# A change to a kernel

A Trainium2 kernel in raw Bass. Each change is traced through the code before it is run; then its result is given, and at the end why.

## The inputs

From the reference program:

~~~python
D_MODEL = 1024
BATCH = 1
SEQ = 512
DEPTH = 2
CTX_LEN = 256
GRID_W = 64
POOL_WINDOWS = (2, 4, 8, 16)
POOL_GROUPS = len(POOL_WINDOWS)
POOL_GROUP_DIM = D_MODEL // 8
POOL_DIM = POOL_GROUPS * POOL_GROUP_DIM
MLA_HEADS = 8
QK_NOPE = 64
QK_ROPE = 32
V_DIM = 64
Q_LORA = D_MODEL // 4
KV_LORA = D_MODEL // 8
QK_DIM = QK_NOPE + QK_ROPE
KV_OFF = POOL_DIM + Q_LORA
MIX_IN = POOL_DIM + Q_LORA + KV_LORA + QK_ROPE
MIX_OUT = POOL_DIM + MLA_HEADS * V_DIM
ROPE_THETA = 10000.0
Q_BLOCK = 128
CONV_WIDTH = 31
N_EXPERTS = 16
EXPERT_FF = D_MODEL
CAPACITY_FACTOR = 2
EPS = 1e-6
N_EVEN = (DEPTH + 1) // 2
N_ODD = DEPTH // 2
kernel_name = "hybrid_pool_mla_conformer_ecmoe_dit"
_drawn_inputs = setup_inputs
def setup_inputs(seed: int = 0) -> dict:
    key = jax.random.key(seed)
    ks = jax.random.split(key, 32)
    nrm = lambda k, shape, s: jax.random.normal(k, shape, jnp.float32) * s
    D, L = D_MODEL, DEPTH
    return {
        "x": nrm(ks[0], (BATCH, SEQ, D), 1.0),
        "c": nrm(ks[1], (BATCH, D), 1.0),
        "ctx": nrm(ks[2], (BATCH, CTX_LEN, D), 1.0),
        "c_ctx": nrm(ks[3], (D,), 1.0),
        "ada_w": nrm(ks[4], (L, D, 6 * D), 0.5 * D ** -0.5),
        "ada_b": nrm(ks[5], (L, 6 * D), 0.02),
        "norm1_g": 1.0 + nrm(ks[6], (L, D), 0.02),
        "norm2_g": 1.0 + nrm(ks[7], (L, D), 0.02),
        "mix_w_in": nrm(ks[8], (N_EVEN, D, MIX_IN), D ** -0.5),
        "pool_w": nrm(ks[9], (N_EVEN, POOL_GROUPS, POOL_GROUP_DIM, POOL_GROUP_DIM), POOL_GROUP_DIM ** -0.5),
        "pool_scale": 1.0 + nrm(ks[10], (N_EVEN, POOL_DIM), 0.1),
        "q_norm_g": 1.0 + nrm(ks[11], (N_EVEN, Q_LORA), 0.02),
        "kv_norm_g": 1.0 + nrm(ks[12], (N_EVEN, KV_LORA), 0.02),
        "w_uq": nrm(ks[13], (N_EVEN, Q_LORA, MLA_HEADS * QK_DIM), Q_LORA ** -0.5),
        "w_ukv": nrm(ks[14], (N_EVEN, KV_LORA, MLA_HEADS * (QK_NOPE + V_DIM)), KV_LORA ** -0.5),
        "mix_w_out": nrm(ks[15], (N_EVEN, MIX_OUT, D), MIX_OUT ** -0.5),
        "conv_w_pw1": nrm(ks[16], (N_ODD, D, 2 * D), D ** -0.5),
        "conv_b_pw1": nrm(ks[17], (N_ODD, 2 * D), 0.02),
        "conv_w_dw": nrm(ks[18], (N_ODD, CONV_WIDTH, D), CONV_WIDTH ** -0.5),
        "conv_b_dw": nrm(ks[19], (N_ODD, D), 0.02),
        "conv_ln_g": 1.0 + nrm(ks[20], (N_ODD, D), 0.02),
        "conv_ln_b": nrm(ks[21], (N_ODD, D), 0.02),
        "conv_w_pw2": nrm(ks[22], (N_ODD, D, D), D ** -0.5),
        "conv_b_pw2": nrm(ks[23], (N_ODD, D), 0.02),
        "router_w": nrm(ks[24], (L, D, N_EXPERTS), D ** -0.5),
        "exp_wg": nrm(ks[25], (L, N_EXPERTS, D, EXPERT_FF), D ** -0.5),
        "exp_wu": nrm(ks[26], (L, N_EXPERTS, D, EXPERT_FF), D ** -0.5),
        "exp_wd": nrm(ks[27], (L, N_EXPERTS, EXPERT_FF, D), EXPERT_FF ** -0.5),
        "final_g": 1.0 + nrm(ks[28], (D,), 0.02),
    }
def setup_inputs(seed=0):
    import zlib
    import numpy as np
    out = dict(_drawn_inputs(seed))
    spreads = {}
    factors = {'ctx': 6.266,
     'c_ctx': 2.984,
     'norm1_g': 8.0,
     'norm2_g': 6.322,
     'q_norm_g': 8.0,
     'kv_norm_g': 8.0,
     'conv_b_pw1': 28.027,
     'conv_b_dw': 26.583,
     'conv_ln_g': 37.239,
     'conv_ln_b': 53.746,
     'conv_b_pw2': 28.82,
     'final_g': 7.479}
    for name, (base, spread) in spreads.items():
        noise = np.random.default_rng([zlib.crc32(name.encode()), seed]).standard_normal(out[name].shape)
        drawn = base * np.exp(spread * noise) if base else spread * noise
        out[name] = __import__('jax').numpy.asarray(drawn.astype(out[name].dtype))
    for name, factor in factors.items():
        out[name] = (out[name] * factor).astype(out[name].dtype)
    return out
~~~

## The kernel

This version passes the check below. Parts that the changes do not touch are left out, as marked.

~~~python
import concourse.bass as bass
import numpy as np
from concourse import mybir
from contextlib import ExitStack
D = 1024
N = 512
NCTX = 256
T = N // 128
CT = NCTX // 128
KT = T + CT
K8 = D // 128
HEADS = 8
# ... lines 13 to 15 left out
QK = NOPE + ROPE
# ... lines 17 to 19 left out
SECTIONS = 12
EARLY = 4
# ... lines 22 to 25 left out
MIX_IN = POOL + LAT
LROW = QL + KVL + 2 * ROPE
CONVW = 31
HALO = CONVW // 2
EXPERTS = 16
PAIRS = EXPERTS // 2
CAP = 2 * N // EXPERTS
# ... lines 33 to 41 left out
LAT_ORDER = [4, 5, 0, 1, 2, 3]
# ... lines 43 to 62 left out
def conv_tables():
# ... lines 64 to 69 left out
        last = np.cos(angle * ((at[:, None] * nyquist) % 128))
        return even, odd, last
    def packed(at):
        even, odd, last = waves(at)
        return even, np.where(freq == 0, last, odd)
    tab = np.zeros((128, TAB_WORDS))
    for i, (w, t) in enumerate(WINDOW_PARTS):
        first, size = WINDOWS[w]
        at = t * 128 + np.arange(128) - (first - HALO)
# ... lines 79 to 106 left out
MID_SUMMED = {(kind, (t + at[0], at[1]) if kind == "inv" else (t, at[0])): (t, k0, k1)
              for t in (1, 2) for kind, at, k0, k1 in MID_TERMS}
MID_SUMMED.update({("pwg", (0, 0)): (0, 0, 1), ("pwa", (0, 0)): (0, 1, 3), ("pwg", (0, 1)): (0, 3, 5), ("pwa", (0, 1)): (0, 5, 8)})
HOLE_SUMMED = {("hT", (0, 1)): (0, 2)}
HOLE_SUMMED.update({(kind, (t, 1)): (3 * t - 1, 3 * t + 2) for kind in ("mix", "pw2") for t in (1, 2)})
def product_and_route(kind):
    first = "V" if kind == "pw2" else "S"
    o = [(kind, (0, 0), "V"), (kind, (0, 1), "V")]
    if kind == "mix":
        o += conditioning(3)
    for t in range(1, T):
# ... lines 118 to 132 stand in the diff
    def pair(kind, i):
        return [(kind, (i, 0), "V"), (kind, (i, 1), "V")]
    def turn(t):
        return [("h1T", (t, 0), "V"), ("h1T", (t, 1), "S")]
    def swish(w):
        return [("lnT", (w, 0), "S"), ("lnT", (w, 1), "S")]
    def glu(t, n):
        return ("pwg", (t, n), "V"), ("pwa", (t, n), "V")
    spec = [("spec", (i,), "S") for i in range(3)]
# ... lines 142 to 163 left out
def place(layer, kind, *args):
    return PLACES[(layer == 1, kind, args)]
def banks():
    out, owner = {}, {}
    def take(n, bank):
# ... lines 169 to 190 left out
def drains(engine, through):
    return sum(e == engine for _, _, e in ITEMS[:through + 1])
# ... lines 193 to 208 left out
GRANULE = {name: g for g, name in enumerate(ORDER)}
G_MIXIN, G_MIXOUT, G_PW1, G_PW2 = (GRANULE[(name, 0)] for name in ("mixin", "mixout", "pw1", "pw2"))
# ... lines 211 to 228 left out
        self.eng, self.sem, self.n = eng, sem, 0
# ... lines 230 to 233 left out
def build(nc, x_in, c_in, ctx_in, cctx_in, ada_w, ada_b, norm1_g, norm2_g, mix_w_in, pool_w, pool_scale,
# ... lines 235 to 239 left out
    AX = mybir.AxisListType
    stack = ExitStack()
    with stack:
        def sb(name, shape):
            return stack.enter_context(nc.sbuf_tensor(name, shape, fp32))
        def sem(name):
            return stack.enter_context(nc.semaphore(name))
# ... lines 247 to 249 left out
        hT = sb("hT", [128, K8, N])
        ident = sb("ident", [128, 128])[:, :]
# ... lines 252 to 277 left out
        ARENA = 11498
# ... lines 279 to 281 left out
            def cut(*shape):
                words = 1
                for s in shape:
                    words *= s
                v = arena[:, here[0]:here[0] + words]
                here[0] += words
                assert here[0] <= ARENA, here[0]
                if len(shape) == 2:
                    v = v.rearrange("p (a b) -> p a b", a=shape[0])
                if len(shape) == 3:
                    v = v.rearrange("p (a b c) -> p a b c", a=shape[0], b=shape[1])
                return v
            return cut
        cut = carver(0)
# ... lines 296 to 333 left out
        cut = carver(0)
# ... lines 335 to 339 left out
        token_iota = cut(N)
        spare_work = arena[:, hot.offset:hot.offset + SLOT_WORDS]
        assert token_iota.offset + N == hot.offset + SLOT_WORDS
# ... lines 343 to 358 stand in the diff
        far_best = cut(CAP)
        far_token = cut(CAP)
        take_far = cut(CAP)
        LISTS = 32 + EXPERTS
        assert take_far.offset + CAP <= hot.offset
        cut = carver(0)
# ... lines 365 to 379 left out
        best_at = stack.enter_context(nc.sbuf_tensor("best_at", [128, CAP], mybir.dt.uint32))
        token_at = stack.enter_context(nc.sbuf_tensor("token_at", [128, PAIRS], mybir.dt.uint32))
        gates = sb("gates", [128, CAP])
        token_row = sb("token_row", [128, CAP])
# ... lines 384 to 387 left out
        PS = stack.enter_context(nc.psum_tensor("PS", [128, 8, N], fp32))
        first_bias_in = sem("first_bias_in")
        edges_in, pads_set, pooled = map(sem, ("edges_in", "pads_set", "pooled"))
        pool_rows_in, router_in, early_sum, mix_sum, mid_sum, hole_sum = map(
            sem, ("pool_rows_in", "router_in", "early_sum", "mix_sum", "mid_sum", "hole_sum"))
        cond_in, consts_in, params_in, small_in, attn_w_in = map(
            sem, ("cond_in", "consts_in", "params_in", "small_in", "attn_w_in"))
        x_arrived = [sem(f"x_arrived{t}") for t in range(T)]
        ctx_arrived = [sem(f"ctx_arrived{t}") for t in range(CT)]
        modulated_v, modulated_s = sem("modulated_v"), sem("modulated_s")
        slot_in = [sem(f"slot_in{q}") for q in range(SLOTS)]
        spare_in = [sem(f"spare_in{i}") for i in range(5)]
        moe_used = sem("moe_used")
        ones_set, cond_ready, filled, drained_v, drained_s = map(
            sem, ("ones_set", "cond_ready", "filled", "drained_v", "drained_s"))
        drained = {"V": drained_v, "S": drained_s}
        v_chain, p_chain = sem("v_chain"), sem("p_chain")
        ssq_ready, rstd_ready, xn_ready = map(sem, ("ssq_ready", "rstd_ready", "xn_ready"))
        cols_ready, gates_saved, g1_in, g2_in = map(sem, ("cols_ready", "gates_saved", "g1_in", "g2_in"))
        late_filled, late_rows, late_turned, late_summed, late_added, section_summed = map(
            sem, ("late_filled", "late_rows", "late_turned", "late_summed", "late_added", "section_summed"))
        lat_ssq_ready, lat_rstd_ready = sem("lat_ssq_ready"), sem("lat_rstd_ready")
        q_staged, k_staged, v_staged, q_projected, k_projected, q_nope_done, k_nope_done, q_rope_done = map(
            sem, ("q_staged", "k_staged", "v_staged", "q_projected", "k_projected", "q_nope_done", "k_nope_done",
                  "q_rope_done"))
        max_step, scores_ready, bias_ready, exp_done, recip_done, exp_scaled, pT_ready, pT_drained, o_ready, o_done = map(
            sem, ("max_step", "scores_ready", "bias_ready", "exp_done", "recip_done", "exp_scaled", "pT_ready",
# ... lines 415 to 420 stand in the diff
            sem, ("iota_set", "hot_built", "xs_filled", "xs_drained_v", "xs_drained_s"))
        first_xs_v, first_xs_s, first_rows_used, last_half_done = map(
            sem, ("first_xs_v", "first_xs_s", "first_rows_used", "last_half_done"))
        rows_in = sem("rows_in")
        silu_done, act_done, aT_filled, aT_drained_v, aT_drained_s, y_done, scat_filled, scat_added = map(
            sem, ("silu_done", "act_done", "aT_filled", "aT_drained_v", "aT_drained_s", "y_done", "scat_filled",
                  "scat_added"))
        tables_in, sig_done, ln_stats_done, ln_rstd_done, ln_ready, bias_in, bias_added = map(
            sem, ("tables_in", "sig_done", "ln_stats_done", "ln_rstd_done", "ln_ready", "bias_in", "bias_added"))
        final_in, out_ready, out_done = sem("final_in"), sem("out_ready"), sem("out_done")
# ... lines 431 to 438 left out
        def half_column(rows, k):
            at = D // 2 * (k // 4)
            return rows[:, at + k % 4:at + D // 2:4]
        def slot(g):
            return ring[:, g % SLOTS, :]
        @block.sync
        def _(sp):
            for t in range(T):
                sp.dma_start(x[:, t, :], x_in[0, t * 128:(t + 1) * 128, :]).then_inc(x_arrived[t], 16)
                if t == 0:
                    sp.dma_start(ident, small_tab[:, 0:128]).then_inc(consts_in, 16)
# ... lines 450 to 469 left out
            def load(g, parts):
                if g >= SLOTS:
                    slot_free(g)
                for dst, src in parts:
                    sp.dma_start(dst, src).then_inc(slot_in[g % SLOTS], 16)
            def load_rows(g, section, b):
                l, at = divmod(section, SECTIONS // 2)
# ... lines 477 to 502 left out
            at = 0
# ... lines 504 to 531 left out
            def load_granule(l, j, q, dst, arrived):
                w = (exp_wg, exp_wu, exp_wd)[q // 4]
                src = w[l, :, :, :].rearrange("(g e) (h p i) n -> g p e h (i n)", e=2, h=2, i=4)
# ... lines 535 to 560 left out
            def load_split(l):
                g = GRANULE[(f"moe{l}", SPLIT)]
                rows = exp_split(l).rearrange("p (i n) -> p i n", i=4)
                to = slot(g).rearrange("p (i n) -> p i n", i=4)
# ... lines 565 to 599 left out
            for i in range(1, LATE):
                l, at = divmod(EARLY + i, SECTIONS // 2)
                for b in range(2):
                    sp.wait_ge(late_filled, 2 * i + b - 1)
                    sp.dma_start(late_slot(b), ada_blocks(l)[at, b, :, :, :])\
                      .then_inc(slot_in[(G_LATE + b) % SLOTS], 16)
            for h in range(2):
                g = G_MIXOUT + h
                load(g, [(slot(g).rearrange("p (k n) -> p k n", k=K8),
                          mix_w_out[0, :, h * N:(h + 1) * N].rearrange("(k p) n -> p k n", p=128))])
# ... lines 610 to 615 stand in the diff
            for h in range(2):
# ... lines 617 to 627 stand in the diff
                sp.dma_start(slot(G_MID + b).rearrange("p (k n) -> p k n", k=4), rows[b, :, :, at:at + D])\
                  .then_inc(slot_in[(G_MID + b) % SLOTS], 16)
            for b in range(2):
                slot_free(G_MID + b)
# ... lines 632 to 655 left out
        def _(pe):
            def wait_granule(g):
                pe.wait_ge(slot_in[g % SLOTS], arrivals(g))
            def transpose(o, i, rows=128):
                return nc.tensor.transpose(o, i, ident[0:rows, 0:rows])
            def drained_through(n, engines="VS"):
                for e in engines:
                    if drains(e, n):
                        pe.wait_ge(drained[e], drains(e, n))
# ... lines 665 to 717 left out
            def keep_warm(count):
                for _ in range(count):
                    nc.tensor.matmul(PS[:, 7, :], ones[:, :], x[:, 0, 0:N], start=True, stop=True)
            def fill(n):
# ... lines 722 to 759 left out
                elif kind == "zpool":
                    g = args[0]
                    wait_granule(G_MIXIN + 1)
                    for k in range(4, K8):
                        if g == T - 1:
                            pe.wait_ge((modulated_v, modulated_s)[k % 2], k // 2 + 1)
                        at = (k - 4) * MIX_IN + g * 128
# ... lines 767 to 777 left out
                elif kind == "latT":
# ... lines 779 to 782 left out
                    row = lat[:, LAT_ORDER.index(t) % 2, :]
# ... lines 784 to 793 left out
                elif kind == "value":
                    kt = args[0]
                    drained_through(place(0, "latT", kt - CT if kt >= CT else T + kt), "S")
# ... lines 797 to 804 left out
                elif kind in ("hT", "h1T"):
                    t, half = args
                    if kind == "hT":
                        pe.wait_ge(drained_v, drains("V", place(l, "pw2" if l else "mix", t, half)))
# ... lines 809 to 813 left out
                elif kind == "shift":
                    pe.wait_ge(shift_ready, 1 + l)
                    last = nc.tensor.matmul(B[:, 0:EXPERTS], ones[:, :], shift_sums[:, :], start=True, stop=True)
                elif kind == "score":
                    t = args[0]
                    for k in range(K8):
                        if k % 4 == 0:
                            turned = place(l, "hT", t, k // 4)
                            pe.wait_ge(drained[ITEMS[turned][2]], drains(ITEMS[turned][2], turned))
                        last = nc.tensor.matmul(B[32 * (k % 4):32 * (k % 4) + 32, 0:128], router[:, k, :],
                                                hT[:, k, t * 128:(t + 1) * 128], start=k < 4, stop=k >= 4)
                elif kind == "logit":
                    t = args[0]
# ... lines 827 to 844 stand in the diff
                    for h in range(2):
                        last = nc.tensor.matmul(B[FREQS * h:FREQS * (h + 1), :],
                                                tab[0:CONVW, TAB_SPEC + FREQS * i:TAB_SPEC + FREQS * (i + 1)],
                                                dw_rows[0:CONVW, h * N:(h + 1) * N], start=True, stop=True)
                elif kind in ("pwg", "pwa"):
                    t, c = args
                    drained_through(place(1, "h1T", t, 1))
                    g = G_PW1 + 2 * c + (kind == "pwa")
                    wait_granule(g)
                    w = slot(g).rearrange("p (k c) -> p k c", k=K8)
                    for k in range(K8):
                        last = nc.tensor.matmul(B, hT[:, k, t * 128:(t + 1) * 128], w[:, k, :],
                                                start=k == 0, stop=k == K8 - 1)
                elif kind == "fwd":
                    w, p = args
                    tiles = window_tiles(w)
                    pe.wait_ge(drained_v, drains("V", place(1, "pwa", tiles[-1], 1)))
# ... lines 862 to 866 left out
                elif kind == "inv":
                    w, h = args
                    if h == 0:
                        pe.wait_ge(drained_v, drains("V", place(1, "fwd", w, 1)))
                        beside, other = bank_of(n + 1)
                        pe.wait_ge(drained[ITEMS[other][2]], drains(ITEMS[other][2], other))
# ... lines 873 to 899 left out
            S = [PS[:, 2 * b:2 * b + 2, :].rearrange("p a b -> p (a b)") for b in range(2)]
# ... lines 901 to 918 left out
            def score(h, odd, qt):
# ... lines 920 to 1103 left out
            def pair(l, j):
# ... lines 1105 to 1131 left out
                if last_pair:
                    for i in range(2 * T):
                        if l == 0 and i == 6:
                            fill(IN_L1)
                            fill(IN_L1 + 1)
                        scatter_part(g, i)
# ... lines 1138 to 1144 stand in the diff
            drained_through(IN_L1 - 1)
            mixture(0)
            for n in range(IN_L1 + 2, len(ITEMS)):
                if ITEMS[n][0] == "score" and ITEMS[n][1][0] < T - 1:
# ... lines 1149 to 1153 left out
        def _(act_e):
            sc = nc.scalar
            def kept_tile(t):
                return PS[:, 2 * t - 4:2 * t - 2, :].rearrange("p a b -> p (a b)")
            def square(m, source, junk):
                sc.activation(junk, source, ACT.Square, accum_out=ssq[:, m:m + 1]).then_inc(ssq_ready, 1)
# ... lines 1160 to 1167 left out
            def drain(n):
# ... lines 1169 to 1171 left out
                if engine == "S":
                    act_e.wait_ge(filled, n + 1)
                    if drains("S", n - 1):
                        act_e.wait_ge(drained_s, drains("S", n - 1))
                if kind == "zlat":
                    t = args[0]
                    act_e.wait_ge(filled, n + 1)
# ... lines 1179 to 1181 left out
                    if t < T:
                        sc.activation(lat_junk[:, 0:QL], B[:, 0:QL], ACT.Square, accum_out=lat_ssq[:, t, 0:1])
                        off = QL
                    sc.activation(lat_junk2, B[:, off:off + KVL], ACT.Square, accum_out=lat_ssq[:, t, 1:2])\
                      .then_inc(lat_ssq_ready, 1)
                    return
                if kind in ("mix", "pw2") and args[1] == 1:
                    t = args[0]
                    act_e.wait_ge(drained_v, drains("V", n))
                    m = NORM[("n2", l)] + t
                    if t >= 2:
                        act_e.wait_ge(xn_saved[t % 2], 8 * T * l + 16)
                    square(m, x[:, t, :], xn[:, t % 2, :])
                    return
# ... lines 1196 to 1202 stand in the diff
                if kind == "pwg":
                    t, c = args
                    act_e.wait_ge(drained_v, drains("V", n))
                    sig = ada_rows[:, c, :]
                    sc.activation(sig, sig, ACT.Sigmoid).then_inc(sig_done, 1)
                    return
                if (kind, args) in (("sel", (2, 1)), ("sel", (MIDDLE[0], 1)), ("sel", (HOLES[1], 1))):
                    act_e.wait_ge(drained_v, drains("V", n))
                    save_gate(*{2: (0, 2), MIDDLE[0]: (1, 2), HOLES[1]: (1, 5)}[args[0]])
                    return
                if kind == "sel" and args[0] == 0:
                    half = args[1]
                    act_e.wait_ge(drained_v, drains("V", n))
                    act_e.wait_ge(drained_s, drains("S", n))
# ... lines 1217 to 1242 left out
                elif kind == "latT":
# ... lines 1244 to 1249 left out
                    at = (t - T if t >= T else CT + t) * 128
                    sc.activation(kvT[:, at:at + 128], B[:, 256:384], ACT.Copy, scale=kvg[:, 0:1])
                    last = sc.activation(kT[64:128, at:at + 128], B[0:64, 384:512], ACT.Copy)
                elif kind == "poolw":
                    last = sc.activation(catT[:, args[0], :], B, ACT.Copy, scale=pscale[:, args[0]:args[0] + 1])
                elif kind == "value":
                    last = sc.activation(values[:, args[0], :], B, ACT.Copy)
                elif kind in ("hT", "h1T"):
                    t, half = args
                    if kind == "hT":
                        last = sc.activation(hT[:, 4 * half:4 * half + 4, t * 128:(t + 1) * 128],
                                             B.rearrange("p (k n) -> p k n", k=4), ACT.Copy)
                    else:
                        act_e.wait_ge(cols_ready, 1)
                        for i in range(4):
                            k = 4 * half + i
# ... lines 1266 to 1273 stand in the diff
                    last = sc.activation(spectra[:, args[0], :], B, ACT.Copy)
                elif kind == "lnT":
                    w, i = args
                    first, size = WINDOWS[w]
                    for q in range(4):
                        k = 4 * i + q
                        last = sc.activation(hT[:, k, first:first + size], B[:, 128 * q:128 * q + size], ACT.Silu,
                                             bias=lnb[:, k:k + 1], scale=lng[:, k:k + 1])
                last.then_inc(drained_s, 1)
# ... lines 1283 to 1296 left out
            S = [PS[:, 2 * b:2 * b + 2, :].rearrange("p a b -> p (a b)") for b in range(2)]
            def queries(h):
# ... lines 1299 to 1301 left out
                sc.activation(qT[0:NOPE, :], PS[0:NOPE, 7, :], ACT.Copy).then_inc(q_nope_done, 1)
# ... lines 1303 to 1352 left out
            def gathered(l, g):
                act_e.wait_ge(xs_filled, g * 2 + 2)
                bank = 5 if isinstance(g, int) and g == PAIRS * l else 1
                for i in range(4):
                    k = 4 + i
                    last = sc.activation(xsT[:, k, :], PS[:, bank, i * 128:(i + 1) * 128], ACT.Identity,
                                         bias=cols[:, l, 3, 0, k:k + 1], scale=amp[:, l, 1, 0, k:k + 1])
# ... lines 1360 to 1393 left out
        def _(dve):
            v = nc.vector
            chain = Chain(dve, v_chain)
            def normalise(m, dst, src):
                dve.wait_ge(rstd_ready, m + 1)
                v.tensor_scalar(dst, src, rstd[:, m:m + 1], None, ALU.mult).then_inc(xn_ready, 1)
# ... lines 1400 to 1415 left out
            def residual(l, t, half, B):
                if t == 0 and half == 0:
                    dve.wait_ge(g1_in, 16 * (l + 1))
                chain(v.tensor_tensor(B, B, g1_row[:, half * N:(half + 1) * N], ALU.mult))
                if l:
                    dve.wait_ge(bias_added, t + 1)
                v.tensor_tensor(x[:, t, half * N:(half + 1) * N], x[:, t, half * N:(half + 1) * N], B, ALU.add)\
                 .then_inc(drained_v, 1)
            def fold_router(l):
                dve.wait_ge(router_in, 32 * (l + 1))
                r = router[:, :, 0:EXPERTS]
                chain(v.tensor_tensor(shift_parts[:, :, :], r, cols[:, l, 3, 0, :].unsqueeze(2).to_broadcast([128, K8, EXPERTS]),
                                      ALU.mult))
# ... lines 1429 to 1438 stand in the diff
                    if r == rounds - 3:
                        v.tensor_copy(ranked_mark[:, :], minus_half[:, :]).then_inc(ranked, 1)
                    rest = left[r % 2][0:LISTS, :]
                    if r < rounds - 1:
# ... lines 1443 to 1463 stand in the diff
            def summed_terms(rows, granule, done, base, k0, k1):
                for k in range(k0, k1):
                    g = GRANULE[granule] + k // 4
                    if k % 4 == 0:
                        dve.wait_ge(slot_in[g % SLOTS], arrivals(g))
                    w = slot(g)[:, k % 4 * D:(k % 4 + 1) * D]
                    if k == 0:
                        v.tensor_scalar(rows, w, cond[:, k, 0:1], None, ALU.mult).then_inc(done, 1)
                    else:
                        dve.wait_ge(done, base + k)
                        v.scalar_tensor_tensor(rows, w, cond[:, k, 0:1], rows, ALU.mult, ALU.add).then_inc(done, 1)
            def hole_terms(l, k0, k1):
                summed_terms(g2_row[:, :], ("hole", 2 * l), hole_sum, K8 * l, k0, k1)
            def early_terms(k0, k1):
                if k0 == 0:
                    dve.wait_ge(cond_ready, 2)
                    dve.wait_ge(filled, place(0, "sel", 0, 1) + 1)
# ... lines 1481 to 1485 left out
            def middle_terms(i, k0, k1):
                if i and k0 == 0:
                    dve.wait_ge(filled, place(1, "sel", MIDDLE[i - 1], 1) + 1)
                for k in range(k0, k1):
# ... lines 1490 to 1493 left out
                    if k == 0:
                        v.tensor_scalar(g2_row[:, :], w, cond[:, k, 0:1], None, ALU.mult).then_inc(mid_sum, 1)
# ... lines 1496 to 1499 left out
            def window_means(g):
# ... lines 1501 to 1509 left out
                while step < width:
                    length -= step
                    to = partial[:, (step.bit_length() + 1) % 2, 0:length]
# ... lines 1513 to 1519 left out
                v.scalar_tensor_tensor(diffT[:, g, :], sums, 1.0 / width, u[:, 8:8 + N], ALU.mult, ALU.subtract)                 .then_inc(pooled, 1)
            def first_section(n, s, half, B):
                ks = slice(4 * half, 4 * half + 4)
                if s == 1:
                    dve.wait_ge(first_bias_in, 16 * 3)
                    section_sum(s, half, B).then_inc(drained_v, 1)
# ... lines 1526 to 1529 left out
                v.scalar_tensor_tensor(amp[:, 0, 0, :, ks], cols[:, 0, 1, :, ks], 1.0,
                                       ng[:, 0, 0, ks].unsqueeze(1).to_broadcast([128, 2, 4]), ALU.add, ALU.mult)\
                 .then_inc(drained_v, 1)
                dve.wait_ge(drained_v, drains("V", n))
                for k in (4 * half, 4 * half + 2):
                    v.tensor_scalar(hT[:, k, :], hT[:, k, :], amp[:, 0, 0, 0, k:k + 1], cols[:, 0, 0, 0, k:k + 1],
                                    ALU.mult, ALU.add).then_inc(modulated_v, 1)
# ... lines 1537 to 1540 left out
                for k in (0, 1, 4, 5):
                    v.tensor_scalar(hcT[:, k, :], hcT[:, k, :], amp[:, 0, 0, 1, k:k + 1], cols[:, 0, 0, 1, k:k + 1],
                                    ALU.mult, ALU.add).then_inc(modulated_v, 1)
            def drain(n):
                l = int(n >= IN_L1)
                kind, args, engine = ITEMS[n]
                B = PS[:, bank_of(n)[0], :]
                if engine != "V":
                    return
                dve.wait_ge(filled, n + 1)
                if n:
                    dve.wait_ge(drained_v, drains("V", n - 1))
                if kind == "params":
                    last = v.tensor_copy(vecT[:, :], B[:, 0:VEC_ROWS])
                elif kind == "sel":
                    s, half = args
                    if s < 2:
                        first_section(n, s, half, B)
                        return
                    if half == 0:
                        section_total(s, 0, B).then_inc(drained_v, 1)
                        return
                    chain(section_total(s, 1, B))
                    if s == 2:
                        dve.wait_ge(small_in, 16 * 13)
                    section_bias(s, 1).then_inc(drained_v, 1)
                    dve.wait_ge(drained_v, drains("V", n))
# ... lines 1568 to 1578 left out
                elif kind == "zlat":
                    t = args[0]
                    seq = LAT_ORDER.index(t)
                    row = lat[:, seq % 2, :]
                    dve.wait_ge(lat_rstd_ready, seq + 1)
                    if seq >= 2:
                        dve.wait_ge(filled, place(0, "latT", LAT_ORDER[seq - 2]) + 1)
# ... lines 1586 to 1613 left out
                elif kind == "hT":
                    t, half = args
                    last = v.tensor_copy(hT[:, 4 * half:4 * half + 4, t * 128:(t + 1) * 128],
                                         B.rearrange("p (k n) -> p k n", k=4))
                elif kind == "h1T":
                    t, half = args
                    for i in range(4):
                        k = 4 * half + i
                        last = v.tensor_scalar(hT[:, k, t * 128:(t + 1) * 128], B[:, i * 128:(i + 1) * 128],
# ... lines 1623 to 1631 stand in the diff
                elif kind == "logit":
                    t = args[0]
                    m = NORM[("n2", l)] + t
# ... lines 1635 to 1654 stand in the diff
                        dve.wait_ge(filled, place(1, "spec", 2) + 1)
                    last = v.tensor_tensor(ada_rows[:, c, :], B, pw1_rows[:, 1, c * N:(c + 1) * N], ALU.add)
                elif kind == "pwa":
                    t, c = args
                    u = xn[:, t, c * N:(c + 1) * N]
                    chain(v.tensor_tensor(u, B, pw1_rows[:, 0, c * N:(c + 1) * N], ALU.add))
                    dve.wait_ge(sig_done, 2 * t + c + 1)
                    last = v.tensor_tensor(u, u, ada_rows[:, c, :], ALU.mult)
                elif kind == "fwd":
                    w, p = args
                    if p == 0 and w:
                        dve.wait_ge(filled, place(1, "inv", w - 1, 1) + 1)
                    elif p == 0:
                        dve.wait_ge(drained_s, drains("S", place(1, "spec", 2)))
# ... lines 1669 to 1674 left out
                elif kind == "inv":
                    w, h = args
                    size = WINDOWS[w][1]
                    if w >= 2:
                        dve.wait_ge(filled, place(1, "lnT", w - 2, 1) + 1)
# ... lines 1680 to 1684 left out
                    v.bn_stats(ln_stats[0:size, h, :], y[:, h * N:(h + 1) * N]).then_inc(drained_v, 1)
                    if h == 1:
                        dve.wait_ge(drained_v, drains("V", n))
# ... lines 1688 to 1710 left out
            S = [PS[:, 2 * b:2 * b + 2, :].rearrange("p a b -> p (a b)") for b in range(2)]
# ... lines 1712 to 1856 left out
        def _(pool):
            p = nc.gpsimd
            chain = Chain(pool, p_chain)
# ... lines 1860 to 1867 left out
            for i in range(2):
                for at in (0, 8 + N):
                    p.memset(u_padded[:, i, at:at + 8], 0.0).then_inc(pads_set, 1)
# ... lines 1871 to 1879 left out
            def stage_queries(h):
# ... lines 1881 to 1883 left out
                for half in range(2):
                    for axis in range(2):
                        to = QK + axis * 16 + half * 8
# ... lines 1887 to 1893 left out
            def stage_two_heads(j):
# ... lines 1895 to 1899 left out
                if isinstance(j, int):
                    pool.wait_ge(drained_v, drains("V", len(L0) - 1))
                    pool.wait_ge(drained_s, drains("S", len(L0) - 1))
# ... lines 1903 to 1906 left out
            stage_two_heads(0)
            with pool.Fori(1, HEADS // 2, 1) as j:
                stage_two_heads(j)
# ... lines 1910 to 1916 stand in the diff
                    p.indirect_dma_start(xs_rows, None, xn_dram[l],
                                         bass.IndirectOffsetOnAxis(ap=token_at[:, j:j + 1], axis=0))                     .then_inc(rows_in, 16)
                    if j == 1:
# ... lines 1920 to 1928 left out
            chain(p.tensor_tensor(bias_row, bias_row, g1_row[:, :], ALU.mult))
            pool.wait_ge(xn_ready, NORM[("n1", 1)] + T)
            for t in range(T):
                p.tensor_tensor(x[:, t, :], x[:, t, :], bias_row, ALU.add).then_inc(bias_added, 1)
# ... lines 1933 to 1982 left out
    arrays, args = {}, []
# ... lines 1984 to 1990 left out
~~~

## The check

Each version is built for the chip and then run in the instruction-level simulator with its race detector on. The run must end, and the outputs must be finite and agree with the reference within bounds. A version can fail by a data race, a semaphore race, a deadlock, NaN or inf, wrong values, a read of memory that it has not written, or a refusal by the build. The simulator fills memory that was never written with NaN and refuses most reads of bytes that still belong to an earlier tile.

## Change 1, to the kernel above

~~~diff
--- before.py
+++ after.py
@@ -118,15 +118,13 @@
         o += [(kind, (t, 0), "V")]
         if t == 1:
             o += [("hT", (0, 0), first), ("shift", (), "V")]
-        if t == T - 1:
-            o += [("affT", (0,), "S")]
         o += [("hT", (t - 1, 1), "V")]
         if t == T - 1:
             o += conditioning(HOLES[kind == "pw2"])
         o += [("score", (t - 1,), "S"), ("hT", (t, 0), "S"), ("logit", (t - 1,), "V")]
         o += [(kind, (t, 1), "V")]
-    o += [("hT", (T - 1, 1), "V"), ("score", (T - 1,), "S"), ("logit", (T - 1,), "V"), ("affT", (1,), "V")]
-    return o + [("slotT", (), "V")]
+    o += [("hT", (T - 1, 1), "V"), ("score", (T - 1,), "S"), ("logit", (T - 1,), "V"), ("affT", (), "V")]
+    return o + [("slotT", (), "V"), ("gateT", (), "V")]
 def mix_items():
     return product_and_route("mix")
 def conv_items():
@@ -343,16 +341,15 @@
         spare = [cut(SLOT_WORDS), hT[:, :, :].rearrange("p a b -> p (a b)")]
         spare_parts = (xn_flat[:, 2 * D:4 * D], cut(2 * D))
         spare_once = (g1_row[:, :], ada_rows[:, :, :].rearrange("p a b -> p (a b)"), xn_flat[:, D:2 * D], g2_row[:, :])
-        ROUTE = ARENA - 224
+        ROUTE = ARENA - 160
         assert spare_parts[1].offset + 2 * D <= arena[:, ROUTE:].offset
         cut = carver(ROUTE)
-        aff = cut(T, EXPERTS)
         shifted = cut(T, EXPERTS)
         aff_cols = cut(3, T)
         gate_col = cut(PAIRS)
         token_col = cut(PAIRS)
         cut = carver(0)
-        affT = cut(N // 2)
+        aff = cut(T, 32)
         left = [cut(N // 2), cut(N // 2)]
         scores_t = left[0].rearrange("p (a n) -> p a n", a=2)
         best = cut(CAP)
@@ -415,6 +412,7 @@
                   "pT_drained", "o_ready", "o_done"))
         odd_keys_set = sem("odd_keys_set")
         aff_exp_done, aff_ready, slots_ready = map(sem, ("aff_exp_done", "aff_ready", "slots_ready"))
+        gates_ready, tokens_set = map(sem, ("gates_ready", "tokens_set"))
         shift_ready, ranked = sem("shift_ready"), sem("ranked")
         xn_saved = [sem("xn_saved_even"), sem("xn_saved_odd")]
         iota_set, hot_built, xs_filled, xs_drained_v, xs_drained_s = map(
@@ -610,6 +608,12 @@
             for b in range(2):
                 load_rows(GRANULE[("hole", b)], HOLES[0], b)
             load_experts(0)
+            def load_pw1(q):
+                g = G_PW1 + q
+                src = pw1[0, :, :].rearrange("(a p i) (h n c) -> h n a p i c", a=2, i=4, h=2, n=2)
+                load(g, [(slot(g).rearrange("p (a i c) -> p a i c", a=2, i=4)[:, a, :, :], src[1 - q % 2, q // 2, a, :, :, :])
+                         for a in range(2)])
+            load_pw1(0)
             sp.dma_start(tab, nc.inline_tensor(conv_tables(), "conv_tables").ap()).then_inc(tables_in, 16)
             sp.wait_ge(moe_used, LAST_SPARED + 1)
             sp.dma_start(dw_rows[0:CONVW, :], w_dw[0, :, :]).then_inc(tables_in, 16)
@@ -617,11 +621,8 @@
                 sp.dma_start(pw1_rows[:, h, :], b_pw1[0, h * D:(h + 1) * D].unsqueeze(0).to_broadcast([128, D]))\
                   .then_inc(tables_in, 16)
             sp.dma_start(dwb_row, b_dw[0, :].unsqueeze(0).to_broadcast([128, D])).then_inc(tables_in, 16)
-            for q in range(4):
-                g = G_PW1 + q
-                src = pw1[0, :, :].rearrange("(a p i) (h n c) -> h n a p i c", a=2, i=4, h=2, n=2)
-                load(g, [(slot(g).rearrange("p (a i c) -> p a i c", a=2, i=4)[:, a, :, :], src[1 - q % 2, q // 2, a, :, :, :])
-                         for a in range(2)])
+            for q in range(1, 4):
+                load_pw1(q)
             def load_middle(i, b):
                 rows = ada_w[1, :, :].rearrange("(p h k) n -> h p k n", h=2, k=4)
                 at = (MIDDLE[i] - SECTIONS // 2) * D
@@ -827,18 +828,26 @@
                     pe.wait_ge(drained_s, drains("S", place(l, "score", t)))
                     last = nc.tensor.matmul(B[:, 0:EXPERTS], scores_t[:, t % 2, :], expert_sum[:, :], start=True, stop=True)
                 elif kind == "affT":
-                    pe.wait_ge(aff_ready, T * l + 2 * args[0] + 2)
-                    for i in range(2):
-                        last = transpose(B[0:EXPERTS, i * 128:(i + 1) * 128], aff[:, 2 * args[0] + i, :])
+                    for t in range(T):
+                        pe.wait_ge(aff_ready, (T + 1) * l + t + 2)
+                        r = 32 * (t // 2)
+                        last = nc.tensor.matmul(B[r:r + 32, t % 2 * 128:(t % 2 + 1) * 128],
+                                                aff[:, t, :], ident, start=True, stop=True)
                 elif kind == "slotT":
                     keep_warm(5)
                     pe.wait_ge(ranked, 1 + l)
                     keep_warm(2)
-                    pe.wait_ge(slots_ready, 1 + l)
-                    for i, row in enumerate((token_row, gates)):
-                        for e in range(2):
-                            last = nc.tensor.matmul(B[64 * e:64 * e + 64, i * PAIRS:(i + 1) * PAIRS], row[0:EXPERTS, :],
-                                                    ident[0:EXPERTS, e:EXPERTS:2], start=True, stop=True)
+                    pe.wait_ge(slots_ready, 2 * (1 + l))
+                    for e in range(2):
+                        at = B[64 * e:64 * e + 64, 0:PAIRS]
+                        nc.tensor.matmul(at, token_row[0:EXPERTS, :], ident[0:EXPERTS, e:EXPERTS:2], start=True, stop=False)
+                        last = nc.tensor.matmul(at, far_token[0:EXPERTS, :], ident[0:EXPERTS, e:EXPERTS:2],
+                                                start=False, stop=True)
+                elif kind == "gateT":
+                    pe.wait_ge(gates_ready, 1 + l)
+                    for e in range(2):
+                        last = nc.tensor.matmul(B[64 * e:64 * e + 64, 0:PAIRS], gates[0:EXPERTS, :],
+                                                ident[0:EXPERTS, e:EXPERTS:2], start=True, stop=True)
                 elif kind == "spec":
                     i = args[0]
                     pe.wait_ge(tables_in, 16 * 5)
@@ -1138,7 +1147,7 @@
                     if l == 0:
                         pe.wait_ge(scat_added, g * 8 + 8)
             def mixture(l):
-                keep_warm(3)
+                keep_warm(2)
                 turn_rows(l, 0)
                 for j in range(PAIRS):
                     pair(l, j)
@@ -1196,7 +1205,7 @@
                 if kind == "logit":
                     t = args[0]
                     act_e.wait_ge(drained_v, drains("V", n))
-                    sc.activation(shifted[:, t, :], shifted[:, t, :], ACT.Exp, accum_out=aff_cols[:, 1, t:t + 1])\
+                    sc.activation(shifted[:, t, :], shifted[:, t, :], ACT.Exp, bias=aff_cols[:, 0, t:t + 1], accum_out=aff_cols[:, 1, t:t + 1])\
                       .then_inc(aff_exp_done, 1)
                     save_rows(l, t)
                     return
@@ -1266,8 +1275,6 @@
                             last = sc.activation(hT[:, k, t * 128:(t + 1) * 128], B[:, i * 128:(i + 1) * 128],
                                                  ACT.Identity, bias=cols[:, 1, 0, 0, k:k + 1],
                                                  scale=amp[:, 1, 0, 0, k:k + 1])
-                elif kind == "affT":
-                    last = sc.activation(affT[0:EXPERTS, :], B[0:EXPERTS, 0:N // 2], ACT.Copy)
                 elif kind == "score":
                     last = sc.activation(scores_t[:, args[0] % 2, :], B[:, 0:128], ACT.Copy)
                 elif kind == "spec":
@@ -1429,10 +1436,9 @@
                 v.tensor_tensor(r, r, amp[:, l, 1, 0, :].unsqueeze(2).to_broadcast([128, K8, EXPERTS]), ALU.mult)
                 v.tensor_reduce(shift_sums[:, :], shift_parts[:, :, :].rearrange("p k e -> p e k"), AX.X, ALU.add)\
                  .then_inc(shift_ready, 1)
-            def choose(l):
-                dve.wait_ge(drained_s, drains("S", place(l, "affT", 0)))
+            def choose(l, B):
                 rounds = CAP // 8
-                src = affT[0:LISTS, :]
+                src = B[0:LISTS, 0:N // 2]
                 for r in range(rounds):
                     top = best[0:LISTS, 8 * r:8 * r + 8]
                     chain(v.max(top, src))
@@ -1443,21 +1449,19 @@
                         v.match_replace(rest, top, src, -1.0).then_inc(v_chain, 1)
                     else:
                         v.tensor_copy(far_best[0:EXPERTS, :], best[32:LISTS, ::-1]).then_inc(v_chain, 1)
-                    v.max_index(best_at[0:LISTS, 8 * r:8 * r + 8], top, src).then_inc(v_chain, 1)
-                    chain.n += 2
+                    v.max_index(best_at[0:LISTS, 8 * r:8 * r + 8], top, src).then_inc(v_chain if r else drained_v, 1)
+                    chain.n += 2 if r else 1
                     dve.wait_ge(v_chain, chain.n)
                     src = rest
                 near_best, near_at = best[0:EXPERTS, :], best_at[0:EXPERTS, :]
                 far, take, to = far_token[0:EXPERTS, :], take_far[0:EXPERTS, :], token_row[0:EXPERTS, :]
                 v.tensor_tensor(take, far_best[0:EXPERTS, :], near_best, ALU.is_gt).then_inc(v_chain, 1)
                 v.tensor_scalar(far, best_at[32:LISTS, ::-1], float(N // 2), None, ALU.add).then_inc(v_chain, 1)
-                v.tensor_copy(to, near_at).then_inc(v_chain, 1)
-                v.tensor_tensor(gates[0:EXPERTS, :], far_best[0:EXPERTS, :], near_best, ALU.max).then_inc(v_chain, 1)
-                chain.n += 4
+                chain.n += 2
                 dve.wait_ge(v_chain, chain.n)
-                chain(v.tensor_tensor(far, far, to, ALU.subtract))
-                chain(v.tensor_tensor(far, far, take, ALU.mult))
-                v.tensor_tensor(to, to, far, ALU.add).then_inc(slots_ready, 1)
+                v.scalar_tensor_tensor(to, take, 0.0, near_at, ALU.is_equal, ALU.mult).then_inc(slots_ready, 1)
+                v.tensor_tensor(far, far, take, ALU.mult).then_inc(slots_ready, 1)
+                v.tensor_tensor(gates[0:EXPERTS, :], far_best[0:EXPERTS, :], near_best, ALU.max).then_inc(gates_ready, 1)
             def section_total(n, half, B):
                 return v.tensor_reduce(section_cols(n)[:, 0, 4 * half:4 * half + 4],
                                        B.rearrange("p (k n) -> p k n", k=4), AX.X, ALU.add)
@@ -1623,9 +1627,7 @@
                                                amp[:, 1, 0, 0, k:k + 1], cols[:, 1, 0, 0, k:k + 1],
                                                ALU.mult, ALU.add)
                 elif kind == "affT":
-                    v.tensor_copy(affT[32:LISTS, :], B[0:EXPERTS, 0:N // 2]).then_inc(drained_v, 1)
-                    dve.wait_ge(drained_v, drains("V", n))
-                    choose(l)
+                    choose(l, B)
                     return
                 elif kind == "shift":
                     last = v.tensor_copy(shift_row[:, :], B[:, 0:EXPERTS])
@@ -1635,20 +1637,20 @@
                     dve.wait_ge(rstd_ready, m + 1)
                     chain(v.scalar_tensor_tensor(shifted[:, t, :], B[:, 0:EXPERTS], rstd[:, m:m + 1], shift_row[:, :],
                                                  ALU.mult, ALU.add))
-                    chain(v.reduce_max(aff_cols[:, 0, t:t + 1], shifted[:, t, :], AX.X))
-                    v.tensor_scalar(shifted[:, t, :], shifted[:, t, :], aff_cols[:, 0, t:t + 1], None, ALU.subtract)\
-                     .then_inc(drained_v, 1)
+                    v.reduce_max(aff_cols[:, 0, t:t + 1], shifted[:, t, :], AX.X, negate=True).then_inc(drained_v, 1)
+                    if t == 0:
+                        v.memset(aff[:, :, EXPERTS:], 0.0).then_inc(aff_ready, 1)
                     dve.wait_ge(aff_exp_done, T * l + t + 1)
                     chain(v.reciprocal(aff_cols[:, 2, t:t + 1], aff_cols[:, 1, t:t + 1]))
-                    v.tensor_scalar(aff[:, t, :], shifted[:, t, :], aff_cols[:, 2, t:t + 1], None, ALU.mult)\
+                    v.tensor_scalar(aff[:, t, 0:EXPERTS], shifted[:, t, :], aff_cols[:, 2, t:t + 1], None, ALU.mult)\
                      .then_inc(aff_ready, 1)
                     normalise(m, xn[:, t % 2, :], x[:, t, :])
                     return
                 elif kind == "slotT":
-                    v.tensor_copy(token_at[:, :], B[:, 0:PAIRS])
-                    v.tensor_copy(token_col, B[:, 0:PAIRS])
-                    v.tensor_copy(gate_col, B[:, PAIRS:2 * PAIRS]).then_inc(drained_v, 1)
-                    return
+                    v.tensor_copy(token_at[:, :], B[:, 0:PAIRS]).then_inc(tokens_set, 1)
+                    last = v.tensor_copy(token_col, B[:, 0:PAIRS])
+                elif kind == "gateT":
+                    last = v.tensor_copy(gate_col, B[:, 0:PAIRS])
                 elif kind == "pwg":
                     t, c = args
                     if args == (0, 0):
@@ -1910,7 +1912,7 @@
             def gather_rows(l):
                 for saved in xn_saved:
                     pool.wait_ge(saved, 8 * T * (l + 1))
-                pool.wait_ge(drained_v, drains("V", place(l, "slotT")))
+                pool.wait_ge(tokens_set, 1 + l)
                 for j in range(PAIRS):
                     if j >= 1:
                         pool.wait_ge(xs_filled, 2 * (PAIRS * l + j))
~~~

### Trace

1. The hunks, in order.
- Items: `("affT",(0,),"S")` goes, `("affT",(),"V")` and `("gateT",(),"V")` stand at the tail. The item count per layer is unchanged.
- Arena: `aff` moves from the ROUTE block to offset 0 as `cut(T, 32)`, 128 words. `affT` (256 words) goes.
- New semaphores `gates_ready`, `tokens_set`.
- SP: `load_pw1(0)` moves ahead of the tables.
- PE: `affT` becomes four matmuls with `ident`, `slotT` accumulates two products, `gateT` is new, and `mixture` has `keep_warm(2)`.
- ACT: Exp takes `bias=aff_cols[:, 0, t:t + 1]`, and the affT copy goes.
- DVE: `choose(l, B)` reads PSUM, the token arithmetic is shortened, and the logit, affT, slotT and gateT drains change.
- Pool: `gather_rows` waits on `tokens_set`.

2. Layout. ROUTE falls from 224 to 160 words. It holds `shifted` 64, `aff_cols` 12, `gate_col` 8 and `token_col` 8, so 92. With the old `aff` in front, `shifted` began at ARENA-160, and it still does. At offset 0, `aff` is 0..127, `left` 128..383 and 384..639, and `best` begins at 640. Everything after is 128 lower, so the `hot.offset` assertion only gets easier.

3. Does an older tensor at arena words 0..255 still live when `aff` and `scores_t` are first written? Before, ACT wrote `scores_t` at 256..511 from score 0, and `affT` at 0..255 before `(kind,(3,1))`. Now DVE writes 0..127 from logit 0 and ACT writes 128..383 from score 0. A tensor read by the last product could not have overlapped the old ranges on partitions 0 to 15. The carvings at lines 296 to 333 are left out, so a small tensor dying between those points cannot be excluded. This stays the weakest place in memory.

4. Logit arithmetic. `reduce_max(..., negate=True)` stores -max, and Exp computes exp(1·shifted + bias), the same shifted exponential. ACTIVATE takes a [128,1] bias. The first instruction is chained and `reduce_max` increments `drained_v`. ACT waits `drained_v` at `drains("V", n)`, so both `shifted` and the bias are complete. One increment per item is kept.

5. `aff_ready`. Layer 0: memset 1, then logits give 2, 3, 4, 5. PE waits `(T+1)*l+t+2`: 2, 3, 4, 5. Layer 1: memset 6, logits 7 to 10, waits 7 to 10. Columns 16..31 of every tile are zeroed before the value 2 or 7, so no unwritten column enters the matmul.

6. The affT product. The stationary operand `aff[:, t, :]` is [128,32] and the moving `ident` [128,128], so the output is [32,128]. t=0,1 go to partitions 0..31, columns 0..127 and 128..255; t=2,3 to partitions 32..63. Each is `start=True, stop=True`. The Trainium skill's PSUM page states that `first_mm` clears bits and not data, so t=1 leaves t=0's numbers alone. `LISTS` is 48: rows 0..15 near, 16..31 zeros, 32..47 far. All are written.

7. `choose` on PSUM. Round 0 does `max`, `match_replace` and `max_index` with `src` in PSUM and `top` in SBUF. VectorE may read PSUM, and the match pairs are exempt from the rule of one PSUM tensor input. `max_index` is the last reader of B and carries the `drained_v` increment, so the bank is released only after all three.

8. Chain counts. In round 0 `max` is chained, `match_replace` adds 1 and `chain.n += 1`; later rounds add 2. Is `best_at[:, 0:8]` visible to the final read, having no `v_chain` increment? Seven later rounds wait for later VectorE instructions, and ScalarE and VectorE queues are strict FIFO, so it closes. `left[0]` written in round 0 overlies `scores_t`, whose last reader is the logit 3 matmul, earlier on PE than the filled affT.

9. Token selection. Old result: near + (far-near)·take. New: `(take == 0) * near_at` plus `far * take`, added by PE. With take=0 this is near, with take=1 far. `far` and `take` are complete at the `chain.n += 2` wait. `near_at` is uint32 and VectorE converts integers to fp32, exact below 512. All operands of the two products start at partition 0.

10. slotT. Each slot has a `start=True, stop=False` matmul and then `start=False, stop=True` on the same 64 partitions and 8 columns. e=0 covers quadrants 0,1 and e=1 quadrants 2,3, so neither clears the other's bits. `slots_ready` rises by 2 a layer and the wait is `2*(1+l)`.

11. gateT. `gates` is written after both slots instructions, then `gates_ready` reaches 1+l. DVE issues it before entering the slotT drain, so PE cannot block on something behind its own output. Could `xsT` overwrite `best` or `far_best` while `gates` is computed? Rows are turned on PE after gateT, which waited `gates_ready`; that orders it. `far_token` is read by PE earlier in that same stream.

12. `tokens_set`. `v.tensor_copy(token_at...)` increments it and Pool waits 1+l before the indirect DMA, which of the slotT drain's outputs reads only `token_at`. Did the lost `drained_v` wait cover anything else? `token_col` is written after that increment. If Pool builds `hot` from `token_col`, the printed lines show no wait; the builders of `hot` are left out. Under `gateT`, DVE first waits `drained_v` for slotT, which covers a DVE reader.

13. Banks. `banks()` is left out. `keep_warm(5)` in slotT writes bank 7 without a wait while `choose` may still be reading affT's bank. A conflict arises only if affT's bank became 7. The tail has as many items as before, shifted by one place, and the allocation cannot be computed from printed lines. Mixture follows `drained_through(IN_L1 - 1)`, which includes gateT.

14. SP. `load_pw1(0)` waits `slot_free(G_PW1)` and then queues 2 DMAs. The granule order within the ring is unchanged: q=0, then 1..3. Could it hold back the tables that a filled layer-1 item needs? The waited slot belongs to an earlier granule already issued by `load_experts(0)`; its use comes from layer 0's expert matmuls. No cycle shows, though `slot_free` is left out.

15. Removed waits. DVE lost `drained_s` for the affT copy, whose writer is gone. PE lost its early `aff_ready` wait; `scores_t` reuse at score 2 is ordered because ACT waits `filled` past logit 0.

16. Weighing. Counts, shapes, values and PSUM flags all agree. Residual risk is a race through unseen lines: arena words 0..255, a Pool reader of `token_col`, or bank 7. The riskiest printed access is `choose` reading PSUM for a whole round; `max_index(...).then_inc(v_chain if r else drained_v, 1)` closes it. The forecast is a pass, with a data race as the alternative.

Verdict before the run: it passes the check (chance of passing: 75 in 100).

### Result

The version passed the check. It also gave the right result on a Trainium2 chip.

## Why change 1 passed

A near version failed with a data race:

~~~text
PsumBankConflict: PSUM bank conflict (core 0): DVE READ(PS) and the earlier PE WRITE(PS) both use PSUM bank 2, partitions 0-31, and nothing orders them: the earlier instruction is PE instruction #830 and engine DVE is only synchronized with PE instructions through #829.
Prior Instruction I-1895 :  PE Matmult wait:S[gates_ready]>=1 out=[dt.float32@PS_set+1032:[[4096, 64], [1, 8]]] in=[dt.float32@ident_set:[[128, 16], [2, 8]], dt.float32@gates_set:[[64, 16], [1, 64]]] start_tensor_calc=True stop_tensor_calc=True tile_size=(32, 64) tile_position=(0, 0) 
[cut]
~~~

From that version to this one (the hunks that bear on the fault; one other is left out):

~~~diff
--- before.py
+++ after.py
@@ -125,5 +125,5 @@
         o += [(kind, (t, 1), "V")]
     o += [("hT", (T - 1, 1), "V"), ("score", (T - 1,), "S"), ("logit", (T - 1,), "V"), ("affT", (), "V")]
-    return o + [("slotT", (), "V")]
+    return o + [("slotT", (), "V"), ("gateT", (), "V")]
 def mix_items():
     return product_and_route("mix")
@@ -844,8 +844,8 @@
                         last = nc.tensor.matmul(at, far_token[0:EXPERTS, :], ident[0:EXPERTS, e:EXPERTS:2],
                                                 start=False, stop=True)
-                    last.then_inc(tokens_turned, 1)
+                elif kind == "gateT":
                     pe.wait_ge(gates_ready, 1 + l)
                     for e in range(2):
-                        last = nc.tensor.matmul(B[64 * e:64 * e + 64, PAIRS:2 * PAIRS], gates[0:EXPERTS, :],
+                        last = nc.tensor.matmul(B[64 * e:64 * e + 64, 0:PAIRS], gates[0:EXPERTS, :],
                                                 ident[0:EXPERTS, e:EXPERTS:2], start=True, stop=True)
                 elif kind == "spec":
@@ -1552,8 +1552,5 @@
                 if engine != "V":
                     return
-                if kind == "slotT":
-                    dve.wait_ge(tokens_turned, 1 + l)
-                else:
-                    dve.wait_ge(filled, n + 1)
+                dve.wait_ge(filled, n + 1)
                 if n:
                     dve.wait_ge(drained_v, drains("V", n - 1))
@@ -1652,8 +1649,7 @@
                 elif kind == "slotT":
                     v.tensor_copy(token_at[:, :], B[:, 0:PAIRS]).then_inc(tokens_set, 1)
-                    dve.wait_ge(filled, n + 1)
-                    v.tensor_copy(token_col, B[:, 0:PAIRS])
-                    v.tensor_copy(gate_col, B[:, PAIRS:2 * PAIRS]).then_inc(drained_v, 1)
-                    return
+                    last = v.tensor_copy(token_col, B[:, 0:PAIRS])
+                elif kind == "gateT":
+                    last = v.tensor_copy(gate_col, B[:, 0:PAIRS])
                 elif kind == "pwg":
                     t, c = args
~~~

The easiest place to break was the hand-over of tokens before the gates are turned. Pool may start once `token_at` is set, while the gate products come later. The passing version gives them an item of their own, `("gateT", (), "V")`, and the slotT drain waits `dve.wait_ge(filled, n + 1)`, so every matmul of that item is complete before DVE reads its bank.

The near version kept both in one item. DVE waited only `tokens_turned`, then read `B[:, 0:PAIRS]`, while PE went on to write `B[64 * e:64 * e + 64, PAIRS:2 * PAIRS]`. The message shows this: the PE write waits on `gates_ready` and starts at word 1032, which is bank 2, column 8. DVE is synchronized only through #829, the write is #830. The reader is likely the `token_at` copy; the message does not name it.

The columns are disjoint, yet the rule, from the Trainium skill's PSUM page and the message, goes by bank and 32-partition quadrant. On a chip that page gives error `PSUM_COLLISION` and mostly wrong read data if the two accesses happen at the same time; the near version's chip run is not run. The bank choice for gateT and the bank wait in `fill` are left out.

The trace in hindsight. The forecast was right. Steps 10 to 12 decide it: they order slotT, gateT and `tokens_set`, but never say that separate items keep the gate write away from the token read. Step 16 calls the `choose` read the riskiest instead.

Step 13 is false in "The tail has as many items as before": after the last logit there were two items, affT and slotT, and now three; the layer total is unchanged because `("affT", (0,), "S")` went.

Steps 3, 13 and 14 left doubts on unseen lines, and step 12 one on `token_col`; the pass shows none in the simulator, and the chip result was right. The end of step 11 (row turning and `xsT`) and step 14's account of the waited slot rested on left-out lines.

To carry over. When a consumer is released before its producer item is finished, check whether the rest of that item still writes the same PSUM bank and quadrant on another engine, even in other columns.
